# A change to a kernel

A Trainium2 kernel in Tile. Each change is traced through the code before it is run; then its result is given, and at the end why.

## The inputs

From the reference program:

~~~python
D_MODEL = 1024
BATCH = 1
SEQ = 2048
DEPTH = 1
HEAD_DIM = 64
SB_HEADS = 8
SB_WIDTH = SB_HEADS * HEAD_DIM
DIFF_HEADS = 4
DIFF_QK_WIDTH = DIFF_HEADS * 2 * HEAD_DIM
DIFF_V_DIM = 2 * HEAD_DIM
DIFF_WIDTH = DIFF_HEADS * DIFF_V_DIM
BLOCK_Q = 128
NORM_EPS = 1e-6
SPLIT_SIZES = (SB_WIDTH, SB_WIDTH, SB_WIDTH, SB_WIDTH,
               DIFF_QK_WIDTH, DIFF_QK_WIDTH, DIFF_WIDTH, DIFF_WIDTH,
               D_MODEL, D_MODEL)
IN_COLS = sum(SPLIT_SIZES)
kernel_name = "stickbreak_diffattn_gated_hybrid"
_drawn_inputs = setup_inputs
def setup_inputs(seed: int = 0) -> dict:
    key = jax.random.key(seed)
    ks = jax.random.split(key, 14)
    f32 = jnp.float32
    nrm = lambda k, shape, s: jax.random.normal(k, shape, f32) * s
    return {
        "x": nrm(ks[0], (BATCH, SEQ, D_MODEL), 1.0),
        "pre_norm_g": 1.0 + nrm(ks[1], (DEPTH, D_MODEL), 0.02),
        "w_in": nrm(ks[2], (DEPTH, D_MODEL, IN_COLS), D_MODEL ** -0.5),
        "b_gate": nrm(ks[3], (DEPTH, 2 * D_MODEL), 0.02),
        "lambda_q1": nrm(ks[4], (DEPTH, HEAD_DIM), 0.1),
        "lambda_k1": nrm(ks[5], (DEPTH, HEAD_DIM), 0.1),
        "lambda_q2": nrm(ks[6], (DEPTH, HEAD_DIM), 0.1),
        "lambda_k2": nrm(ks[7], (DEPTH, HEAD_DIM), 0.1),
        "subln_g": 1.0 + nrm(ks[8], (DEPTH, DIFF_V_DIM), 0.02),
        "w_o_sb": nrm(ks[9], (DEPTH, SB_WIDTH, D_MODEL), SB_WIDTH ** -0.5),
        "w_o_diff": nrm(ks[10], (DEPTH, DIFF_WIDTH, D_MODEL), DIFF_WIDTH ** -0.5),
        "w_out": nrm(ks[11], (DEPTH, D_MODEL, D_MODEL), D_MODEL ** -0.5),
        "post_norm_g": 1.0 + nrm(ks[12], (DEPTH, D_MODEL), 0.02),
    }
def setup_inputs(seed=0):
    import zlib
    import numpy as np
    out = dict(_drawn_inputs(seed))
    spreads = {}
    factors = {'b_gate': 8.0,
     'lambda_k1': 3.14,
     'lambda_q2': 3.304,
     'subln_g': 4.951,
     'post_norm_g': 4.086}
    for name, (base, spread) in spreads.items():
        noise = np.random.default_rng([zlib.crc32(name.encode()), seed]).standard_normal(out[name].shape)
        drawn = base * np.exp(spread * noise) if base else spread * noise
        out[name] = __import__('jax').numpy.asarray(drawn.astype(out[name].dtype))
    for name, factor in factors.items():
        out[name] = (out[name] * factor).astype(out[name].dtype)
    return out
~~~

## The kernel

This version passes the check below. Parts that the changes do not touch are left out, as marked.

~~~python
from contextlib import ExitStack
import concourse.bass as bass
import concourse.tile as tile
from concourse import mybir
from concourse.masks import make_identity
from concourse._compat import with_exitstack
F32 = mybir.dt.float32
F32R = mybir.dt.float32r
BF16 = mybir.dt.bfloat16
F16 = mybir.dt.float16
I32 = mybir.dt.int32
AF = mybir.ActivationFunctionType
ALU = mybir.AluOpType
AX = mybir.AxisListType
PSUM = bass.MemoryType.PSUM
DRAM = bass.MemoryType.DRAM
P = 128
S = 2048
DM = 1024
NC = DM // P
HALF = 1024
CH = 512
CQ = 256
NPAIR = 4
NDIFF = 4
EPS = 1e-6
LATER = 150
# ... lines 28 to 37 stand in the diff
SIDES = ((2, 2, 2, 2, 2, 2, 2, 6), (1, 1, 1, 2, 3, 3, 4, 5))
SCALE = 0.125
LAMBDA_INIT = 0.2
SLOPES = [2.0 ** (-8.0 * (h + 1) / NDIFF) for h in range(NDIFF)]
BIG = 1e30
OFF = dict(sb_q=0, sb_k=512, sb_v=1024, sb_z=1536, df_q=2048, df_k=2560, df_v=3072, df_z=3584, g=4096)
def key_chunks(L):
    out = []
    for c in range(0, L, HALF):
        end = min(L, c + HALF)
        while c < end:
            rest = end - c
            w = rest - 256 if CH < rest < CH + 256 else min(CH, rest)
# ... lines 51 to 59 stand in the diff
    hpool = ctx.enter_context(tc.tile_pool(name="hpool", bufs=2))
    small = ctx.enter_context(tc.tile_pool(name="small", bufs=2))
    psS = ctx.enter_context(tc.tile_pool(name="psS", bufs=3, space=PSUM))
# ... lines 63 to 95 stand in the diff
        for _ in range(3):
            nc.vector.tensor_mul(t, yf, yf)
            nc.vector.scalar_tensor_tensor(t, t, -0.5, v, ALU.mult, ALU.mult)
            nc.vector.scalar_tensor_tensor(yf, t, 1.5, yf, ALU.add, ALU.mult)
        return yf
    class lane:
# ... lines 102 to 110 stand in the diff
        nc.sync.dma_start(raw, src)
        nc.gpsimd.tensor_scalar(hi, raw, 1.0, 0.0, ALU.mult, ALU.add)
# ... lines 113 to 157 stand in the diff
        nc.scalar.activation(ls[:, 2:4], ls[:, 0:2], AF.Sigmoid)
        nc.scalar.activation(ls[:, 4:6], ls[:, 0:2], AF.Sigmoid, scale=-1.0)
        nc.vector.reciprocal(ls[:, 4:6], ls[:, 4:6])
        nc.vector.tensor_mul(ls[:, 2:4], ls[:, 2:4], ls[:, 4:6])
        nc.vector.tensor_sub(neglam, ls[:, 3:4], ls[:, 2:3])
        nc.vector.tensor_scalar_add(neglam, neglam, -LAMBDA_INIT)
# ... lines 164 to 170 stand in the diff
            rs = slice(t0 + r * P, t0 + (r + 1) * P)
            if tags[r] == "row":
                xt = [T([P, CH], F32, f"x_{hf}_{gl}_{r}{m}", "row") for m in range(2)]
                for m in range(2):
                    nc.sync.dma_start(xt[m], x2[rs, m * CH:(m + 1) * CH])
                parts = xt
            else:
                whole = T([P, DM], F32, f"x_{hf}_{gl}_{r}", tags[r])
                nc.sync.dma_start(whole, x2[rs, :])
                xt, parts = [whole], [whole[:, m * CH:(m + 1) * CH] for m in range(2)]
            for m in range(2):
                part, total = parts[m], ss[:, 4 * m + r:4 * m + r + 1]
                if first and m:
                    nc.vector.tensor_tensor_reduce(sqs[m], part, part, scale=1.0, scalar=0.0, op0=ALU.mult, op1=ALU.add, accum_out=total)
                else:
# ... lines 186 to 192 stand in the diff
            for k, (xt, _) in enumerate(xs[r2]):
                for t in xt:
                    if first and k == 0:
                        nc.scalar.activation(t, t, AF.Copy, scale=rstd[:, k:k + 1])
                    else:
# ... lines 198 to 210 stand in the diff
            nc.scalar.activation(hh[:, c, :], ps, AF.Copy, scale=gpre[:, c:c + 1])
# ... lines 212 to 218 stand in the diff
    def with_first(hf, tiles, store, tag, name):
        out_ = []
        for i, (t, d) in enumerate(zip(tiles, store)):
# ... lines 222 to 229 left out
    def proj_k(st, col, hf, idx, name):
# ... lines 231 to 233 left out
        for gl in range(2):
            ps = proj_ps(w, hf, gl, f"{name}_ps{gl}")
# ... lines 236 to 246 left out
        for gl in range(2):
# ... lines 248 to 261 left out
        ps = proj_ps(w, hf, gl, name)
        sg = T([P, CH], F32, f"{name}_sg", "dv")
        nc.scalar.activation(sg, ps, AF.Sigmoid)
        zs = T([P, CH], F32, f"{name}_zs", "zs")
        nc.vector.tensor_mul(zs, ps, sg)
        return zs
    def side(hf):
# ... lines 269 to 275 left out
        def g(k):
            w = load_w(OFF["g"] + k * P, f"g{hf}{k}_w")
            for gl in range(2):
                t0 = hf * HALF + gl * CH
                ps = proj_ps(w, hf, gl, f"g{hf}{k}{gl}")
                zs = T([P, CH], F32, f"g{hf}{k}{gl}_s", "zs")
# ... lines 282 to 285 left out
    def sb_project(p, hf):
        n = f"s{hf}{p}"
        st = {}
        def v():
            w = load_w(OFF["sb_v"] + p * P, f"{n}v_w")
            V = [T([P, 8, P], F32R, f"{n}v_{hd}", "V") for hd in range(2)]
            for gl in range(2):
                ps = proj_ps(w, hf, gl, f"{n}v_ps{gl}")
                vt = T([P, CH], F32, f"{n}vt{gl}", "vt")
                nc.scalar.activation(vt, ps, AF.Copy)
                dv = T([P, CH], F32, f"{n}dv{gl}", "dv")
# ... lines 297 to 303 stand in the diff
                b0 = gl * 4
                for hd in range(2):
                    hi, lo = (slice(0, 64), slice(64, 128)) if hd == 0 else (slice(64, 128), slice(0, 64))
                    src = pt[:, :, hd * 64:(hd + 1) * 64]
# ... lines 308 to 312 left out
        def z():
            w = load_w(OFF["sb_z"] + p * P, f"{n}z_w")
            for gl in range(2):
                t0 = hf * HALF + gl * CH
                zs = proj_z(hf, gl, w, f"{n}z{gl}")
# ... lines 318 to 320 left out
    def store_u(u, idx, t0, name):
# ... lines 322 to 325 left out
        copy(uh_dram[idx][:, t0:t0 + CH], uh)
        copy(ul_dram[idx][:, t0:t0 + CH], ul)
# ... lines 328 to 338 stand in the diff
            for r in range(4):
# ... lines 340 to 348 stand in the diff
                nc.gpsimd.tensor_scalar(g, b, -1.0, 1.0, ALU.mult, ALU.add)
                init = 0.0 if kc == G else prev[r][:, 0:1]
                nc.vector.tensor_tensor_scan(g[:, ::-1], g[:, ::-1], b[:, ::-1], init, ALU.mult, ALU.subtract)
# ... lines 352 to 360 stand in the diff
                if m0 < c0:
                    nc.gpsimd.memset(hi[:, m0:c0].bitcast(F32), 0.0)
                    nc.gpsimd.memset(lo[:, m0:c0].bitcast(F32), 0.0)
                nc.scalar.activation(hi[:, c0:], pt[:, c0:], AF.Copy)
                nc.vector.tensor_sub(lo[:, c0:], pt[:, c0:], hi[:, c0:].bitcast(F32))
# ... lines 366 to 372 stand in the diff
        nc.vector.tensor_add(u[own], O[own], u[own])
    def sb_attend(p, hf, st):
        us = [T([P, CH], F32, f"u{hf}{p}{gl}", "u") for gl in range(2)]
        zs = zb_dram[p][:, hf * HALF:(hf + 1) * HALF]
# ... lines 377 to 383 left out
        for gl in range(2):
# ... lines 385 to 392 left out
    def df_project(d, hf):
        n = f"d{hf}{d}"
        st = {}
        def v():
            w = load_w(OFF["df_v"] + d * P, f"{n}v_w")
            V = [T([P, 8, P], F32R, f"{n}v_{e}", "V") for e in range(2)]
            for gl in range(2):
# ... lines 400 to 406 stand in the diff
                bs = slice(gl * 4, gl * 4 + 4)
                nc.scalar.activation(V[0][:, bs, :], pt, AF.Copy)
                nc.vector.tensor_sub(V[1][:, bs, :], pt, V[0][:, bs, :].bitcast(F32))
# ... lines 410 to 413 left out
    def df_row(d, hf, ii, st, bias, l1):
        n = f"f{hf}{d}"
        K, Q = st["K"], st["Q"]
        bm, bd = bias
# ... lines 418 to 429 stand in the diff
                b0 = S - P - P * i + c0
                own = P if ci == len(ck) - 1 else 0
                pieces = [(0, w - own, bm[:, b0:b0 + w - own], ci)] if w > own else []
# ... lines 433 to 437 left out
        for m in range(2):
            mx = mxs[m]
            if n_mx:
                nc.vector.tensor_reduce(mx[:, 5:6], mx[:, :n_mx], axis=AX.X, op=ALU.max)
# ... lines 442 to 448 stand in the diff
        if len(ck) > 1:
            nc.vector.tensor_reduce(l1[:, ii, :], sums[:, :, :len(ck)], axis=AX.X, op=ALU.add)
        nc.vector.reciprocal(l2, l1[:, ii, 1:2])
        nc.vector.scalar_tensor_tensor(l2, l1[:, ii, 0:1], l2, neglam, ALU.mult, ALU.mult)
        for k, (c, w) in enumerate(ck):
            nc.vector.scalar_tensor_tensor(rows[0][k][:, :w], rows[1][k][:, :w], l2, rows[0][k][:, :w], ALU.mult, ALU.add)
        return {(c + o) // P: rows[0][k][:, o:o + P] for k, (c, w) in enumerate(ck) for o in range(0, w, P)}
    def df_pair(d, hf, ii, st, rows, O):
        n = f"f{hf}{d}"
# ... lines 458 to 469 stand in the diff
                nc.gpsimd.memset(hi[:, 2 * P:3 * P].bitcast(F32), 0.0)
                nc.gpsimd.memset(lo[:, 2 * P:3 * P].bitcast(F32), 0.0)
            for cs in (slice(0, 2 * P), slice(3 * P, 4 * P)) if edge else (slice(0, CH),):
                nc.scalar.activation(hi[:, cs], pt[:, cs], AF.Copy)
                nc.vector.tensor_sub(lo[:, cs], pt[:, cs], hi[:, cs].bitcast(F32))
            for jj in range(2):
                j = j0 + jj
                vh, vl = (V[e][j // 8][:, j % 8, :] for e in range(2))
# ... lines 478 to 484 stand in the diff
        bd = T([P, P], BF16, f"{n}_bd", "bd")
        for k in range(4):
            bi = T([P, CH], I32, f"{n}_bi{k}", "row")
            nc.gpsimd.iota(bi, pattern=[[1, CH]], base=P - S + k * CH, channel_multiplier=-1)
            w = CH - k // 3 * P
# ... lines 490 to 501 stand in the diff
                if ii % 2:
                    df_pair(d, hf, ii, st, rows, O[:, (ii % 4 - 1) * P:(ii % 4 + 1) * P])
                    rows = []
# ... lines 505 to 525 stand in the diff
            store_u(u, 4 + d, t0, f"{n}us{gl}")
# ... lines 527 to 534 stand in the diff
                split_w(src, hi[:, c, :], lo[:, c, :], T([P, CH], F32, f"wo_raw{m}{c}", "Q"), nc.vector)
            tiles.append((hi, lo))
        return tiles
    def load_wout():
        out_ = []
# ... lines 540 to 546 stand in the diff
                        for h in range(2):
                            t = T([P, 2, CH], F32R, f"wt{m}{k}{e}{h}", "KV"[k])
                            parts[e][4 * k + 2 * h:4 * k + 2 * h + 2] = [t[:, c, :] for c in range(2)]
# ... lines 550 to 553 left out
    def load_u(q):
        t0 = q * CQ
        parts = []
# ... lines 557 to 562 left out
    def merge(q, wo):
        U = load_u(q)
        t0 = q * CQ
# ... lines 566 to 577 stand in the diff
                with lane(LATER):
                    mm3(ps[:, br, :], w, U, range(4 * br, 4 * br + 4))
# ... lines 580 to 583 left out
            nc.vector.tensor_sub(ml[db], gt[:, 0, :], mh[db].bitcast(F32))
        return mh, ml
    def finish(q, M, wt, pgb):
# ... lines 587 to 599 stand in the diff
                        nc.tensor.matmul(ps, M[a][c][:, tb * P:(tb + 1) * P], wt[m][b][c], start=i == 0, stop=i == 3 * NC - 1)
                        i += 1
                sq = T([P, CH], F32, f"osq{q}{tb}{m}", "vt")
                orow = T([P, CH], F32, f"or{q}{tb}{m}", "Tl")
                nc.scalar.activation(sq, ps, AF.Square, accum_out=ss[:, m:m + 1])
# ... lines 605 to 611 stand in the diff
            for m in range(2):
# ... lines 613 to 622 stand in the diff
        def do(f):
            count[f] = count.get(f, 0) + 1
# ... lines 625 to 635 left out
        for k, (hf, sb, i) in enumerate(heads):
# ... lines 637 to 642 left out
            fill, st2 = [], None
# ... lines 644 to 653 left out
            else:
                fill = mine[:-4] + [mine[-4], mine[-2]] * 2
            total = 8 * hf + 4.8 if sb else sum(range(8 * hf + 1, 8 * hf + 9))
# ... lines 657 to 663 stand in the diff
                    do(fill[done])
# ... lines 665 to 671 stand in the diff
                steps, st2 = project(*nxt)
                for f in steps[:2]:
# ... lines 674 to 682 left out
        wt = load_wout()
        pgb = [T([P, CH], F32, f"pgb{m}", "u") for m in range(2)]
        for m in range(2):
            nc.sync.dma_start(pgb[m], post_g[:, m * CH:(m + 1) * CH].to_broadcast((P, CH)))
        for q in range(S // CQ):
# ... lines 688 to 693 stand in the diff
    import numpy as _np
    import concourse.bacc as _bacc
    import concourse.tile as _tile
# ... lines 697 to 699 left out
    arrays, args = {}, []
    for name in _INS:
        a = _np.ascontiguousarray(inputs[name])
        arrays[f"in_{name}_dram"] = a
        args.append(nc.dram_tensor(f"in_{name}_dram", a.shape, _mybir.dt.from_np(a.dtype), kind="ExternalInput").ap())
    for i, (shape, dtype) in enumerate(_OUTS):
        dt = _mybir.dt.from_np(_np.dtype(dtype))
        args.append(nc.dram_tensor(f"out_{i}_dram", shape, dt, kind="ExternalOutput").ap())
# ... lines 708 to 712 left out
~~~

## The check

Each version is built for the chip and then run in the instruction-level simulator with its race detector on. The run must end, and the outputs must be finite and agree with the reference within bounds. A version can fail by a data race, a semaphore race, a deadlock, NaN or inf, wrong values, a read of memory that it has not written, or a refusal by the build. The simulator fills memory that was never written with NaN and refuses most reads of bytes that still belong to an earlier tile. Tile gives a tile its slot at its first write; tiles of one tag take their slots in the order in which the code first writes them, while other ready work may be reordered; a deadlock over slots is found when the kernel is built.

## Change 1, to the kernel above

~~~diff
--- before.py
+++ after.py
@@ -28,10 +28,7 @@
 LATER_AV = 50
 LATER_DF = 200
 LEAD = -1
-AHEAD = 2
-PACE = "S"
 ORDER = ("Skkvvqq", "kkvvSqq", "kkvvSzzqq")
-EACH = 4
 FBANKS = ("S", "T", "S", "T", "S", "O", "pj")
 HBANKS = (("S", "T"), ("S", "T"))
 XTAGS = (("V",) * 4, ("row",) * 4)
@@ -51,9 +48,241 @@
             out.append((c, w))
             c += w
     return out
+class Tile_:
+    def __init__(self, pool, tag, bufs, shape, dtype, name):
+        self.pool, self.tag, self.bufs, self.shape, self.dtype, self.name = pool, tag, bufs, tuple(shape), dtype, name
+        self.real, self.log, self.users, self.free = None, [], 0, None
+    def make(self):
+        if self.real is None:
+            kw = {"tag": self.tag} if self.tag else {}
+            if self.bufs:
+                kw["bufs"] = self.bufs
+            self.real = self.pool.tile(list(self.shape), self.dtype, name=self.name, **kw)
+        return self.real
+class View:
+    def __init__(self, tile_, path=(), box=None, dims=None):
+        self.tile, self.path = tile_, path
+        self.box = box if box is not None else tuple((0, n) for n in tile_.shape)
+        self.dims = dims if dims is not None else tuple(range(len(tile_.shape)))
+    @property
+    def shape(self):
+        return tuple(1 if d is None else self.box[d][1] - self.box[d][0] for d in self.dims)
+    def __getitem__(self, key):
+        key = key if isinstance(key, tuple) else (key,)
+        box, dims, at = list(self.box), [], 0
+        for k in key:
+            if k is None:
+                dims.append(None)
+                continue
+            d = self.dims[at]
+            at += 1
+            if d is None:
+                dims += [] if isinstance(k, int) else [None]
+                continue
+            lo, hi = box[d]
+            if isinstance(k, int):
+                box[d] = (lo + k, lo + k + 1)
+                continue
+            if k.step in (None, 1):
+                a, b, _ = k.indices(hi - lo)
+                box[d] = (lo + a, lo + b)
+            dims.append(d)
+        return View(self.tile, (*self.path, ("at", key)), tuple(box), (*dims, *self.dims[at:]))
+    def bitcast(self, dtype):
+        return View(self.tile, (*self.path, ("as", dtype)), self.box, self.dims)
+    def real(self):
+        r = self.tile.make()
+        for what, x in self.path:
+            r = r[x] if what == "at" else r.bitcast(x)
+        return r
+class Op:
+    __slots__ = ("n", "engine", "call", "args", "kw", "outs", "ins", "prio", "succ", "left", "ready", "new", "took", "lag", "start", "end", "weights")
+ENGINES = ("tensor", "scalar", "vector", "gpsimd", "sync")
+class Recorder:
+    def __init__(self, nc):
+        self.nc, self.ops, self.lane, self.fifo = nc, [], 0, {}
+        for e in ENGINES:
+            setattr(self, e, _Engine(self, e))
+    def tile(self, pool, shape, dtype, name, tag=None, bufs=None, depth=None):
+        t = Tile_(pool, tag, bufs, shape, dtype, name)
+        if depth:
+            t.free = self.fifo.setdefault((id(pool), tag), [depth, []])
+        return View(t)
+    def record(self, engine, call, args, kw):
+        o = Op()
+        o.n, o.engine, o.call, o.args, o.kw = len(self.ops), engine, call, args, kw
+        o.prio = o.n + self.lane
+        views = [a for a in args if isinstance(a, View)]
+        o.outs = [args[0]] if isinstance(args[0], View) else []
+        o.outs += [v for k, v in kw.items() if k == "accum_out"]
+        o.ins = [v for v in args[1:] if isinstance(v, View)] + [v for k, v in kw.items() if k != "accum_out" and isinstance(v, View)]
+        o.succ, o.left, o.ready, o.new = {}, 0, 0.0, []
+        before = {}
+        for views, write in ((o.ins, False), (o.outs, True)):
+            for v in views:
+                log = v.tile.log
+                for m, box, wrote in log:
+                    if (write or wrote) and m is not o and all(a < d and c < b for (a, b), (c, d) in zip(v.box, box)):
+                        before[m.n] = m
+        for views, write in ((o.ins, False), (o.outs, True)):
+            for v in views:
+                t = v.tile
+                if write:
+                    t.log = [x for x in t.log if not all(a <= c and d <= b for (a, b), (c, d) in zip(v.box, x[1]))]
+                t.log.append((o, v.box, write))
+        for m in before.values():
+            m.succ[o.n] = o
+        o.left = len(before)
+        for t in {v.tile for v in (*o.outs, *o.ins)}:
+            if not t.users:
+                o.new.append(t)
+                if t.free is not None:
+                    t.free[1].append(t)
+            t.users += 1
+        o.took, o.lag = cost(o)
+        o.weights = o.call == "transpose"
+        self.ops.append(o)
+        return o
+class _Engine:
+    def __init__(self, rec, name):
+        self.rec, self.name = rec, name
+    def __getattr__(self, call):
+        return lambda *args, **kw: self.rec.record(self.name, call, args, kw)
+def cost(o):
+    v = o.outs[0] if o.outs else o.ins[0]
+    n = 1
+    for k in (o.ins[0] if o.call in ("tensor_reduce",) else v).shape[1:]:
+        n *= k
+    if o.engine == "tensor":
+        t = 109.0 if o.call == "transpose" else 5 + 0.4415 * max(n, 256)
+        return t, n / 2.4 + 215
+    if o.engine == "scalar":
+        t = 70 + 0.833 * n + (90 if any(isinstance(o.kw.get(k), View) for k in ("scale", "bias")) else 0)
+        extra = 190 if "accum_out" in o.kw else 0
+        return t + extra, t + extra + 110
+    if o.engine == "vector":
+        if o.call == "tensor_tensor_scan":
+            t = 60 + 2.4 * n
+        elif o.call in ("tensor_scalar", "tensor_scalar_mul", "tensor_scalar_add", "tensor_copy", "memset"):
+            t = 110 + 0.7 * n
+        elif o.call == "tensor_tensor_reduce":
+            t = 150 + 1.06 * n
+        else:
+            t = 80 + 1.09 * n
+        return t, t + 80
+    if o.engine == "gpsimd":
+        t = {"tensor_tensor": 130 + 2.4 * n, "tensor_sub": 130 + 2.4 * n, "tensor_add": 130 + 2.4 * n, "memset": 180 + 0.2 * n}.get(o.call, 150 + 1.0 * n)
+        return t, t + 60
+    size = 4.0 * 128 * n
+    return 70.0, 2100 + size / 150
+HOP = 60.0
+STATIONARY = 100.0
+SLACK = 150.0
+def plan(rec):
+    import heapq
+    now, order = 0.0, []
+    free = dict.fromkeys(ENGINES, 0.0)
+    waiting = {e: [] for e in ENGINES}
+    ripe = {e: [] for e in ENGINES}
+    events, n_event = [], 0
+    dma = 0.0
+    live = {}
+    blocked = {}
+    def can_take(o):
+        for t in o.new:
+            q = t.free
+            if q is None or t.real == "held":
+                continue
+            if q[1][0] is not t or q[0] <= 0:
+                return q
+        return None
+    def offer(o):
+        heapq.heappush(waiting[o.engine], (o.ready, o.n, o))
+    for o in rec.ops:
+        if not o.left:
+            offer(o)
+    done = 0
+    while done < len(rec.ops):
+        progress = False
+        for e in ENGINES:
+            if free[e] > now:
+                continue
+            w, r = waiting[e], ripe[e]
+            while w and w[0][0] <= now:
+                _, _, o = heapq.heappop(w)
+                heapq.heappush(r, (o.prio, o.n, o))
+            put_back, took = [], None
+            while r:
+                x = heapq.heappop(r)
+                q = can_take(x[2])
+                if q is None:
+                    took = x[2]
+                    break
+                blocked.setdefault(id(q), (q, []))[1].append(x)
+            if took is None:
+                continue
+            o = took
+            progress = True
+            o.start, free[e] = now, now + o.took
+            if e == "sync":
+                dma = max(dma, now) + (o.lag - 2100) * 0.6
+                o.end = dma + 2100
+            else:
+                o.end = now + o.lag
+            order.append(o)
+            done += 1
+            for t in o.new:
+                if t.free is not None:
+                    assert t.free[1].pop(0) is t
+                    t.free[0] -= 1
+                    wake(blocked, t.free, ripe, heapq)
+            for s in o.succ.values():
+                if s.engine == e and e != "sync":
+                    at = now + o.took
+                else:
+                    at = o.end + HOP + (SLACK if s.engine == "tensor" else 0)
+                    if s.engine == "tensor" and s.call == "transpose":
+                        at += STATIONARY
+                s.ready = max(s.ready, at)
+                s.left -= 1
+                if not s.left:
+                    offer(s)
+                    heapq.heappush(events, s.ready)
+            for t in {v.tile for v in (*o.outs, *o.ins)}:
+                t.users -= 1
+                live[t] = max(live.get(t, 0.0), o.end)
+                if not t.users and t.free is not None:
+                    n_event += 1
+                    heapq.heappush(events, live[t] + HOP)
+                    heapq.heappush(blocked.setdefault("ends", []), (live[t] + HOP, n_event, t.free))
+            heapq.heappush(events, free[e])
+        if progress:
+            continue
+        assert events, stuck(blocked)
+        now = max(now, heapq.heappop(events))
+        ends = blocked.get("ends", [])
+        while ends and ends[0][0] <= now:
+            q = heapq.heappop(ends)[2]
+            q[0] += 1
+            wake(blocked, q, ripe, heapq)
+    return order
+def stuck(blocked):
+    return [(q[1][0].tag, q[0], q[1][0].name, [x[2].outs[0].tile.name for x in xs][:4]) for k, (q, xs) in ((k, v) for k, v in blocked.items() if k != "ends")]
+def wake(blocked, q, ripe, heapq):
+    for x in blocked.pop(id(q), (q, []))[1]:
+        heapq.heappush(ripe[x[2].engine], x)
+def issue(rec, tc, order):
+    last = {}
+    def real(a):
+        return a.real() if isinstance(a, View) else a
+    for o in order:
+        i = getattr(getattr(rec.nc, o.engine), o.call)(*map(real, o.args), **{k: real(v) for k, v in o.kw.items()}).ins
+        if o.engine in last:
+            tc.add_manual_dep(i, last[o.engine], mybir.DependencyInfo(mybir.DependencyClass.NoSync, mybir.DependencyReason.DATA), reason="plan")
+        last[o.engine] = i.name
 @with_exitstack
 def hybrid_layer(ctx: ExitStack, tc: tile.TileContext, x, pre_g, w_in, b_gate, lq1, lk1, lq2, lk2, subln_g, w_o_sb, w_o_df, w_out, post_g, out):
-    nc = tc.nc
+    rec = nc = Recorder(tc.nc)
     x2, out2, w2 = x[0], out[0], w_in[0]
     const = ctx.enter_context(tc.tile_pool(name="const", bufs=1))
     dram = ctx.enter_context(tc.tile_pool(name="dram", bufs=1, space=DRAM))
@@ -63,33 +292,30 @@
     psT = ctx.enter_context(tc.tile_pool(name="psT", bufs=2, space=PSUM))
     psO = ctx.enter_context(tc.tile_pool(name="psO", bufs=1, space=PSUM))
     psP = ctx.enter_context(tc.tile_pool(name="psP", bufs=2, space=PSUM))
+    def pooled(pool, depth):
+        return lambda shape, dt, name, tag: rec.tile(pool, shape, dt, name, tag, depth=depth)
+    hp, sm, tS, tT, tO, tP = pooled(hpool, 2), pooled(small, 2), pooled(psS, 3), pooled(psT, 2), pooled(psO, 1), pooled(psP, 2)
     ident = const.tile([P, P], F32, name="ident")
-    make_identity(nc, ident)
-    tc.cur_priority += 1000
-    gpre = const.tile([P, NC], F32, name="gpre")
-    bg = const.tile([P, 16], F32, name="bg")
-    sg08 = const.tile([P, 1], F32, name="sg08")
-    with nc.allow_non_contiguous_dma(reason="small vectors"):
-        with tc.high_priority():
-            nc.sync.dma_start(gpre, pre_g[0].rearrange("(c p) -> p c", p=P))
+    make_identity(tc.nc, ident)
+    gpre, bg, sg08, neglam, vcarry = (rec.tile(const, [P, n], F32, name) for name, n in (("gpre", NC), ("bg", 16), ("sg08", 1), ("neglam", 1), ("vcarry", NPAIR)))
+    ctx.enter_context(tc.nc.allow_non_contiguous_dma(reason="small vectors"))
+    nc.sync.dma_start(gpre, pre_g[0].rearrange("(c p) -> p c", p=P))
+    k_dram = [rec.tile(dram, [P, HALF], F32R, f"k_dram{i}") for i in range(16)]
+    v_dram = [rec.tile(dram, [P, 8, P], F32R, f"v_dram{i}") for i in range(8)]
+    vd_dram = [rec.tile(dram, [P, 8, P], F32R, f"vd_dram{i}") for i in range(2 * NDIFF)]
+    zb_dram = [rec.tile(dram, [P, S], F32, f"zb_dram{i}") for i in range(NPAIR)]
+    z_dram = [rec.tile(dram, [P, S], F32, f"z_dram{i}") for i in range(NDIFF)]
+    g_dram = [rec.tile(dram, [P, S], F32, f"g_dram{i}") for i in range(16)]
+    uh_dram = [rec.tile(dram, [P, S], F32R, f"uh_dram{i}") for i in range(8)]
+    ul_dram = [rec.tile(dram, [P, S], F32R, f"ul_dram{i}") for i in range(8)]
+    def load_constants():
         nc.sync.dma_start(bg, b_gate[0].rearrange("(c p) -> p c", p=P))
         nc.sync.dma_start(sg08, subln_g[0].rearrange("(p o) -> p o", o=1))
-    nc.vector.tensor_scalar_mul(sg08, sg08, 1.0 - LAMBDA_INIT)
-    neglam = const.tile([P, 1], F32, name="neglam")
-    tc.cur_priority -= 1000
-    k_dram = [dram.tile([P, HALF], F32R, name=f"k_dram{i}") for i in range(16)]
-    v_dram = [dram.tile([P, 8, P], F32R, name=f"v_dram{i}") for i in range(8)]
-    vd_dram = [dram.tile([P, 8, P], F32R, name=f"vd_dram{i}") for i in range(2 * NDIFF)]
-    zb_dram = [dram.tile([P, S], F32, name=f"zb_dram{i}") for i in range(NPAIR)]
-    z_dram = [dram.tile([P, S], F32, name=f"z_dram{i}") for i in range(NDIFF)]
-    g_dram = [dram.tile([P, S], F32, name=f"g_dram{i}") for i in range(16)]
-    uh_dram = [dram.tile([P, S], F32R, name=f"uh_dram{i}") for i in range(8)]
-    ul_dram = [dram.tile([P, S], F32R, name=f"ul_dram{i}") for i in range(8)]
-    vcarry = const.tile([P, NPAIR], F32, name="vcarry")
-    nc.vector.memset(vcarry, 0.0)
+        nc.vector.tensor_scalar_mul(sg08, sg08, 1.0 - LAMBDA_INIT)
+        nc.vector.memset(vcarry, 0.0)
     def rsqrt(v, n, name):
-        y = small.tile([P, 8], I32, name=f"{name}_y", tag="rs_y")[:, :n]
-        t = small.tile([P, 8], F32, name=f"{name}_t", tag="rs_t")[:, :n]
+        y = sm([P, 8], I32, name=f"{name}_y", tag="rs_y")[:, :n]
+        t = sm([P, 8], F32, name=f"{name}_t", tag="rs_t")[:, :n]
         nc.vector.tensor_scalar(y, v.bitcast(I32), 1, None, ALU.logical_shift_right)
         nc.vector.tensor_scalar(y, y, -1.0, 1597463007.0, ALU.mult, ALU.add)
         yf = y.bitcast(F32)
@@ -102,9 +328,9 @@
         def __init__(self, off):
             self.off = off
         def __enter__(self):
-            tc.cur_priority = tc.cur_priority + self.off
+            rec.lane += self.off
         def __exit__(self, *e):
-            tc.cur_priority = tc.cur_priority - self.off
+            rec.lane -= self.off
     def copy(dst, src):
         nc.sync.dma_start(dst.bitcast(F32), src.bitcast(F32))
     def split_w(src, hi, lo, raw, engine):
@@ -113,45 +339,32 @@
         engine.tensor_sub(lo, raw, hi.bitcast(F32))
     ULO = nc.gpsimd
     WLO = nc.gpsimd
-    early_w = {}
-    pace = {"fill": [], "att": []}
-    def mark(kind, ins):
-        if kind in PACE:
-            pace["att"].append(ins.ins)
-    def pace_products():
-        fill, att = pace["fill"], pace["att"]
-        for f in range(0, len(fill), EACH):
-            ins, seen = fill[f]
-            at = min(len(att) * f // len(fill) - AHEAD, seen - 1)
-            if at >= 0:
-                tc.add_manual_dep(ins, att[at].name, mybir.DependencyInfo(mybir.DependencyClass.NoSync, mybir.DependencyReason.DATA), reason="pace")
-        fill.clear()
-        att.clear()
+    early_w, wp = {}, None
     def load_w(col, name):
         if col in early_w:
             return early_w.pop(col)
-        hi = wpool.tile([P, 8, P], F32R, name=f"{name}_hi", tag="w_hi")
-        lo = wpool.tile([P, 8, P], F32R, name=f"{name}_lo", tag="w_lo")
+        hi = wp([P, 8, P], F32R, name=f"{name}_hi", tag="w_hi")
+        lo = wp([P, 8, P], F32R, name=f"{name}_lo", tag="w_lo")
         src = w2[:, col:col + P].rearrange("(c p) n -> p c n", p=P)
         for k in range(2):
             cs = slice(4 * k, 4 * k + 4)
-            split_w(src[:, cs, :], hi[:, cs, :], lo[:, cs, :], wpool.tile([P, 4, P], F32, name=f"{name}_raw{k}", tag="raw"), WLO)
+            split_w(src[:, cs, :], hi[:, cs, :], lo[:, cs, :], wp([P, 4, P], F32, name=f"{name}_raw{k}", tag="raw"), WLO)
         return hi, lo
     def mm3(ps, w, r, cs):
         n, last = 0, 3 * len(cs) - 1
         for c in cs:
             for a, b in ((w[0], r[0]), (w[0], r[1]), (w[1], r[0])):
-                pace["fill"].append((nc.tensor.matmul(ps, a[:, c, :], b[c], start=n == 0, stop=n == last).ins, len(pace["att"])))
+                nc.tensor.matmul(ps, a[:, c, :], b[c], start=n == 0, stop=n == last)
                 n += 1
-    BUFS = {"K": 6, "V": 6, "Q": 8, "row": 16, "Th": 2, "Tl": 3, "vt": 1, "dv": 1, "zs": 2, "u": 2, "bm": 1, "bd": 1}
+    BUFS = {"K": 6, "V": 6, "Q": 8, "row": 12, "rb": 4, "Th": 2, "Tl": 3, "vt": 1, "dv": 1, "zs": 2, "u": 2, "bm": 1, "bd": 1}
     apool = None
     def T(shape, dt, name, tag):
-        return apool.tile(shape, dt, name=name, tag=tag, bufs=BUFS[tag])
+        return rec.tile(apool, shape, dt, name, tag, BUFS[tag], BUFS[tag])
     def load_lambda():
         lv = T([P, 4, 64], F32, "lv", "vt")
         for i, a in enumerate((lq1, lk1, lq2, lk2)):
             nc.sync.dma_start(lv[:, i, :], a.to_broadcast((P, 64)))
-        ls = small.tile([P, 8], F32, name="ls", tag="rs_t")
+        ls = sm([P, 8], F32, name="ls", tag="rs_t")
         lscr = T([P, 64], F32, "lscr", "dv")
         for i in range(2):
             nc.vector.tensor_tensor_reduce(lscr, lv[:, 2 * i, :], lv[:, 2 * i + 1, :], scale=1.0, scalar=0.0, op0=ALU.mult, op1=ALU.add, accum_out=ls[:, i:i + 1])
@@ -164,7 +377,7 @@
     hT = {}
     def load_x(hf, gl, tags, first=False):
         t0 = hf * HALF + gl * CH
-        ss = small.tile([P, 8], F32, name=f"xss_{hf}_{gl}", tag="xss")
+        ss = sm([P, 8], F32, name=f"xss_{hf}_{gl}", tag="xss")
         xs = []
         sqs = [T([P, CH], F32, f"xsq_{hf}_{gl}_{m}", ("vt", "dv")[m]) for m in range(2)]
         for r in range(4):
@@ -186,7 +399,7 @@
                     nc.scalar.activation(sqs[m], part, AF.Square, accum_out=total)
             xs.append((xt, parts))
         for r2 in (slice(0, 2), slice(2, 4)):
-            v = small.tile([P, 2], F32, name=f"xv_{hf}_{gl}_{r2.start}", tag="xv")
+            v = sm([P, 2], F32, name=f"xv_{hf}_{gl}_{r2.start}", tag="xv")
             nc.vector.tensor_add(v, ss[:, r2], ss[:, 4 + r2.start:4 + r2.stop])
             nc.vector.tensor_scalar(v, v, 1.0 / DM, EPS, ALU.mult, ALU.add)
             rstd = rsqrt(v, 2, f"xr_{hf}_{gl}_{r2.start}")
@@ -198,13 +411,12 @@
                         nc.vector.tensor_scalar_mul(t, t, rstd[:, k:k + 1])
         return [parts for _, parts in xs]
     def build_h(hf, gl, xs):
-        hh = hpool.tile([P, NC, CH], F32R, name=f"hh_{hf}_{gl}", tag="hh")
-        hl = hpool.tile([P, NC, CH], F32R, name=f"hl_{hf}_{gl}", tag="hl")
+        hh = hp([P, NC, CH], F32R, name=f"hh_{hf}_{gl}", tag="hh")
+        hl = hp([P, NC, CH], F32R, name=f"hl_{hf}_{gl}", tag="hl")
         for c in range(NC):
             banks = FBANKS if hf == 0 and gl == 0 else HBANKS[hf]
             tag = banks[c % len(banks)]
-            pool = {"pj": psP, "S": psS, "T": psT, "O": psO}[tag]
-            ps = pool.tile([P, CH], F32, name=f"hps_{hf}_{gl}_{c}", tag=tag)
+            ps = {"pj": tP, "S": tS, "T": tT, "O": tO}[tag]([P, CH], F32, name=f"hps_{hf}_{gl}_{c}", tag=tag)
             with lane(LATER):
                 for r in range(4):
                     nc.tensor.transpose(ps[:, r * P:(r + 1) * P], xs[r][c // 4][:, c % 4 * P:(c % 4 + 1) * P], ident)
@@ -212,7 +424,7 @@
             nc.vector.scalar_tensor_tensor(hl[:, c, :], ps, gpre[:, c:c + 1], hh[:, c, :].bitcast(F32), ALU.mult, ALU.subtract)
         hT[hf, gl] = [[t[:, c, :] for c in range(NC)] for t in (hh, hl)]
     def proj_ps(w, hf, gl, name):
-        ps = psP.tile([P, CH], F32, name=name, tag="pj")
+        ps = tP([P, CH], F32, name=name, tag="pj")
         with lane(LATER):
             mm3(ps, w, hT[hf, gl], range(NC))
         return ps
@@ -297,7 +509,7 @@
                 nc.vector.tensor_sub(dv[:, 0:1], vcarry[:, p:p + 1], vt[:, 0:1])
                 nc.vector.tensor_sub(dv[:, 1:], vt[:, 0:CH - 1], vt[:, 1:])
                 nc.vector.tensor_copy(vcarry[:, p:p + 1], vt[:, CH - 1:])
-                pt = psP.tile([P, 4, P], F32, name=f"{n}vps{gl}", tag="pj")
+                pt = tP([P, 4, P], F32, name=f"{n}vps{gl}", tag="pj")
                 with lane(LATER):
                     for b in range(4):
                         nc.tensor.transpose(pt[:, b, :], dv[:, b * P:(b + 1) * P], ident)
@@ -328,11 +540,11 @@
     def qk(ps, K, q, qs, c0, ww):
         ks = K[c0 // HALF][:, c0 % HALF:c0 % HALF + ww]
         nc.tensor.matmul(ps[:, :ww], q[0][:, qs], ks, start=True, stop=False)
-        mark("S", nc.tensor.matmul(ps[:, :ww], q[1][:, qs], ks, start=False, stop=True))
+        nc.tensor.matmul(ps[:, :ww], q[1][:, qs], ks, start=False, stop=True)
     def sb_group(p, hf, hd, gl, K, V, q, u):
         n = f"a{hf}{p}{hd}{gl}"
         G = 2 * hf + gl
-        O = psO.tile([P, CH], F32, name=f"{n}_O", tag="O")
+        O = tO([P, CH], F32, name=f"{n}_O", tag="O")
         prev = None
         for kc in range(G, -1, -1):
             R = [T([P, CH], F32, f"{n}_R{kc}{r}", "row") for r in range(4)]
@@ -340,9 +552,9 @@
                 w = P * (r + 1) if kc == G else CH
                 ww = max(w, 256)
                 qs = slice(r * P, (r + 1) * P)
-                ps = psS.tile([P, CH], F32, name=f"{n}_S{kc}{r}", tag="S")
+                ps = tS([P, CH], F32, name=f"{n}_S{kc}{r}", tag="S")
                 qk(ps, K, q, qs, kc * CH, ww)
-                b, g = T([P, CH], F32, f"{n}_b{kc}{r}", "row")[:, :w], R[r][:, :w]
+                b, g = T([P, CH], F32, f"{n}_b{kc}{r}", "rb")[:, :w], R[r][:, :w]
                 nc.scalar.activation(b, ps[:, :w], AF.Sigmoid, scale=SCALE)
                 if kc == G:
                     nc.gpsimd.affine_select(b[:, qs], b[:, qs], pattern=[[-1, P]], compare_op=ALU.is_gt, fill=0.0, base=0, channel_multiplier=1)
@@ -352,9 +564,9 @@
             prev = R
             for j in range(4):
                 r0 = j if kc == G else 0
-                pt = psT.tile([P, CH], F32, name=f"{n}_T{kc}{j}", tag="T")
+                pt = tT([P, CH], F32, name=f"{n}_T{kc}{j}", tag="T")
                 for r in range(r0, 4):
-                    mark("T", nc.tensor.transpose(pt[:, r * P:(r + 1) * P], R[r][:, j * P:(j + 1) * P], ident))
+                    nc.tensor.transpose(pt[:, r * P:(r + 1) * P], R[r][:, j * P:(j + 1) * P], ident)
                 hi = T([P, CH], F32R, f"{n}_h{kc}{j}", "Th")
                 lo = T([P, CH], F32R, f"{n}_l{kc}{j}", "Tl")
                 c0, m0 = r0 * P, min(r0 * P, 256)
@@ -366,7 +578,7 @@
                 lhs = V[kc // 2][:, (kc % 2) * 4 + j, :]
                 with lane(LATER_AV):
                     nc.tensor.matmul(O[:, m0:], lhs, hi[:, m0:], start=kc == G and j == 0, stop=False)
-                    mark("O", nc.tensor.matmul(O[:, m0:], lhs, lo[:, m0:], start=False, stop=kc == 0 and j == 3))
+                    nc.tensor.matmul(O[:, m0:], lhs, lo[:, m0:], start=False, stop=kc == 0 and j == 3)
             yield 0.7 if kc == G else 1
         own, other = (slice(0, 64), slice(64, 128)) if hd == 0 else (slice(64, 128), slice(0, 64))
         nc.scalar.activation(u[own], O[other], AF.Copy)
@@ -400,7 +612,7 @@
                 ps = proj_ps(w, hf, gl, f"{n}v_ps{gl}")
                 vt = T([P, CH], F32, f"{n}vt{gl}", "vt")
                 nc.scalar.activation(vt, ps, AF.Copy)
-                pt = psP.tile([P, 4, P], F32, name=f"{n}vps{gl}", tag="pj")
+                pt = tP([P, 4, P], F32, name=f"{n}vps{gl}", tag="pj")
                 with lane(LATER):
                     for b in range(4):
                         nc.tensor.transpose(pt[:, b, :], vt[:, b * P:(b + 1) * P], ident)
@@ -418,12 +630,12 @@
         i = 8 * hf + ii
         L = P * (i + 1)
         gl, qs = ii // 4, slice((ii % 4) * P, (ii % 4 + 1) * P)
-        l2 = small.tile([P, 1], F32, name=f"{n}_l2_{ii}", tag="dl2")
-        mxs = [small.tile([P, 8], F32, name=f"{n}_mx{m}_{ii}", tag="mx") for m in range(2)]
+        l2 = sm([P, 1], F32, name=f"{n}_l2_{ii}", tag="dl2")
+        mxs = [sm([P, 8], F32, name=f"{n}_mx{m}_{ii}", tag="mx") for m in range(2)]
         ck = key_chunks(L)
-        rows = [[T([P, CH], F32, f"{n}_row{m}{k}_{ii}", "row") for k in range(len(ck))] for m in range(2)]
+        rows = [[T([P, CH], F32, f"{n}_row{m}{k}_{ii}", ("row", "rb")[m]) for k in range(len(ck))] for m in range(2)]
         for ci, (c0, w) in enumerate(ck):
-            pss = [psS.tile([P, CH], F32, name=f"{n}_S{ii}{m}{ci}", tag="S") for m in range(2)]
+            pss = [tS([P, CH], F32, name=f"{n}_S{ii}{m}{ci}", tag="S") for m in range(2)]
             for m in range(2):
                 qk(pss[m], K[m], Q[m][gl], qs, c0, max(w, 256))
             for m in range(2):
@@ -442,7 +654,7 @@
                 nc.vector.tensor_scalar(mx[:, 7:8], mx[:, 5:6], mx[:, 6:7], -1.0, ALU.max, ALU.mult)
             else:
                 nc.vector.tensor_scalar(mx[:, 7:8], mx[:, 6:7], -1.0, None, ALU.mult)
-        sums = small.tile([P, 2, 4], F32, name=f"{n}_sums_{ii}", tag="dsums") if len(ck) > 1 else l1[:, ii, :, None]
+        sums = sm([P, 2, 4], F32, name=f"{n}_sums_{ii}", tag="dsums") if len(ck) > 1 else l1[:, ii, :, None]
         for k, (c, w) in enumerate(ck):
             for m in range(2):
                 nc.scalar.activation(rows[m][k][:, :w], rows[m][k][:, :w], AF.Exp, bias=mxs[m][:, 7:8], accum_out=sums[:, m, k:k + 1])
@@ -458,12 +670,12 @@
         V = st["V"]
         i = 8 * hf + ii
         for j0 in range(0, i, 2):
-            pt = psT.tile([P, CH], F32, name=f"{n}_T{ii}{j0}", tag="T")
+            pt = tT([P, CH], F32, name=f"{n}_T{ii}{j0}", tag="T")
             edge = j0 + 1 == i
             for jj in range(2):
                 for b in range(2):
                     if not (edge and jj == 1 and b == 0):
-                        mark("T", nc.tensor.transpose(pt[:, (2 * jj + b) * P:(2 * jj + b + 1) * P], rows[b][j0 + jj], ident))
+                        nc.tensor.transpose(pt[:, (2 * jj + b) * P:(2 * jj + b + 1) * P], rows[b][j0 + jj], ident)
             hi = T([P, CH], F32R, f"{n}_h{ii}{j0}", "Th")
             lo = T([P, CH], F32R, f"{n}_l{ii}{j0}", "Tl")
             if edge:
@@ -478,7 +690,7 @@
                 ms = slice(2 * jj * P, 2 * (jj + 1) * P)
                 for e, (a, r) in enumerate(((vh, hi), (vh, lo), (vl, hi))):
                     with lane(LATER_DF):
-                        mark("O", nc.tensor.matmul(O, a, r[:, ms], start=j == 0 and e == 0, stop=j == i and e == 2))
+                        nc.tensor.matmul(O, a, r[:, ms], start=j == 0 and e == 0, stop=j == i and e == 2)
     def df_attend(d, hf, st):
         n = f"f{hf}{d}"
         bm = T([P, S - P], F16, f"{n}_bm", "bm")
@@ -490,12 +702,12 @@
             nc.gpsimd.tensor_scalar(bm[:, k * CH:k * CH + w], bi[:, :w], SLOPES[d], 0.0, ALU.mult, ALU.add)
         nc.gpsimd.tensor_scalar(bd, bi[:, CH - P:], SLOPES[d], 0.0, ALU.mult, ALU.add)
         nc.gpsimd.affine_select(bd, bd, pattern=[[-1, P]], compare_op=ALU.is_ge, fill=-BIG, base=0, channel_multiplier=1)
-        l1 = small.tile([P, 8, 2], F32, name=f"{n}_l1", tag="dl1")
+        l1 = sm([P, 8, 2], F32, name=f"{n}_l1", tag="dl1")
         for gl in range(2):
             t0 = hf * HALF + gl * CH
             u = T([P, CH], F32, f"{n}_u{gl}", "u")
             nc.sync.dma_start(u, z_dram[d][:, t0:t0 + CH])
-            O = psO.tile([P, CH], F32, name=f"{n}_O{gl}", tag="O")
+            O = tO([P, CH], F32, name=f"{n}_O{gl}", tag="O")
             rows = []
             for ii in range(4 * gl, 4 * gl + 4):
                 rows.append(df_row(d, hf, ii, st, (bm, bd), l1))
@@ -505,21 +717,21 @@
                 yield 8 * hf + ii + 1
             ot = T([P, CH], F32, f"{n}_ot{gl}", "vt")
             nc.scalar.activation(ot, O, AF.Copy)
-            po = psT.tile([P, CH], F32, name=f"{n}_UO{gl}", tag="T")
-            ss = small.tile([P, 4], F32, name=f"{n}_ss{gl}", tag="dss")
+            po = tT([P, CH], F32, name=f"{n}_UO{gl}", tag="T")
+            ss = sm([P, 4], F32, name=f"{n}_ss{gl}", tag="dss")
             for b in range(4):
                 nc.tensor.transpose(po[:, b * P:(b + 1) * P], ot[:, b * P:(b + 1) * P], ident)
             o = T([P, CH], F32, f"{n}_o{gl}", "dv")
             for b in range(4):
                 nc.scalar.activation(o[:, b * P:(b + 1) * P], po[:, b * P:(b + 1) * P], AF.Square, accum_out=ss[:, b:b + 1])
-            v = small.tile([P, 4], F32, name=f"{n}_v{gl}", tag="dv_")
+            v = sm([P, 4], F32, name=f"{n}_v{gl}", tag="dv_")
             nc.vector.tensor_mul(v, l1[:, 4 * gl:4 * gl + 4, 0], l1[:, 4 * gl:4 * gl + 4, 0])
             nc.vector.tensor_scalar_mul(v, v, EPS)
             nc.vector.scalar_tensor_tensor(v, ss, 1.0 / P, v, ALU.mult, ALU.add)
             rstd = rsqrt(v, 4, f"{n}_r{gl}")
             for b in range(4):
                 nc.vector.tensor_scalar_mul(o[:, b * P:(b + 1) * P], po[:, b * P:(b + 1) * P], rstd[:, b:b + 1])
-            pt = psT.tile([P, CH], F32, name=f"{n}_UT{gl}", tag="T")
+            pt = tT([P, CH], F32, name=f"{n}_UT{gl}", tag="T")
             for b in range(4):
                 nc.tensor.transpose(pt[:, b * P:(b + 1) * P], o[:, b * P:(b + 1) * P], ident)
             nc.vector.scalar_tensor_tensor(u, pt, sg08, u, ALU.mult, ALU.mult)
@@ -527,8 +739,8 @@
     def load_wo():
         tiles = []
         for m in range(2):
-            lo = hpool.tile([P, NC, CH], F32R, name=f"wol{m}", tag="hl")
-            hi = hpool.tile([P, NC, CH], F32R, name=f"woh{m}", tag="hh")
+            lo = hp([P, NC, CH], F32R, name=f"wol{m}", tag="hl")
+            hi = hp([P, NC, CH], F32R, name=f"woh{m}", tag="hh")
             cs = slice(m * CH, (m + 1) * CH)
             for c in range(NC):
                 src = (w_o_sb, w_o_df)[c // 4][0][(c % 4) * P:(c % 4 + 1) * P, cs]
@@ -540,7 +752,7 @@
         for m in range(2):
             parts = [[None] * NC, [None] * NC]
             if m:
-                parts = [[T([P, CH], F32R, f"wt{m}{e}{c}", "row") for c in range(NC)] for e in range(2)]
+                parts = [[T([P, CH], F32R, f"wt{m}{e}{c}", "rb" if e and c % 2 else "row") for c in range(NC)] for e in range(2)]
             else:
                 for k in range(2):
                     for e in (1, 0):
@@ -566,12 +778,12 @@
         if q % 2:
             mh, ml = ([T([P, 2, CQ], F32R, f"m{q}{part}{k}", "Q") for k in range(4)] for part in range(2))
         else:
-            mh, ml = ([wpool.tile([P, 4, CQ], F32R, name=f"m{q}{part}{k}", tag=("w_hi", "w_lo")[part]) for k in range(2)] for part in range(2))
+            mh, ml = ([wp([P, 4, CQ], F32R, name=f"m{q}{part}{k}", tag=("w_hi", "w_lo")[part]) for k in range(2)] for part in range(2))
         mh, ml = ([t[:, c, :] for t in ts_ for c in range(t.shape[1])] for ts_ in (mh, ml))
         for db in range(8):
             n = f"y{q}{db}"
             w = [t[:, :, (db % 4) * P:(db % 4 + 1) * P] for t in wo[db // 4]]
-            ps = psP.tile([P, 2, CQ], F32, name=n, tag="pj")
+            ps = tP([P, 2, CQ], F32, name=n, tag="pj")
             gt = T([P, 2, CQ], F32, f"{n}g", "zs")
             for br in range(2):
                 nc.sync.dma_start(gt[:, br, :], g_dram[8 * br + db][:, t0:t0 + CQ])
@@ -587,13 +799,13 @@
         t0 = q * CQ
         for tb in range(CQ // P):
             rs = slice(t0 + tb * P, t0 + (tb + 1) * P)
-            ss = small.tile([P, 2], F32, name=f"oss{q}{tb}", tag="oss")
+            ss = sm([P, 2], F32, name=f"oss{q}{tb}", tag="oss")
             xrs, ors = [], []
             for m in range(2):
                 cs = slice(m * CH, (m + 1) * CH)
                 xr = T([P, CH], F32, f"xr{q}{tb}{m}", "Th")
                 nc.sync.dma_start(xr, x2[rs, cs])
-                ps = psS.tile([P, CH], F32, name=f"o{q}{tb}{m}", tag="S")
+                ps = tS([P, CH], F32, name=f"o{q}{tb}{m}", tag="S")
                 i = 0
                 for c in range(NC):
                     for a, b in ((0, 0), (0, 1), (1, 0)):
@@ -605,7 +817,7 @@
                 nc.vector.tensor_mul(orow, ps, pgb[m])
                 xrs.append(xr)
                 ors.append(orow)
-            v = small.tile([P, 1], F32, name=f"ov{q}{tb}", tag="ov")
+            v = sm([P, 1], F32, name=f"ov{q}{tb}", tag="ov")
             nc.vector.tensor_add(v, ss[:, 0:1], ss[:, 1:2])
             nc.vector.tensor_scalar(v, v, 1.0 / DM, EPS, ALU.mult, ALU.add)
             rstd = rsqrt(v, 1, f"orr{q}{tb}")
@@ -613,10 +825,12 @@
                 nc.vector.scalar_tensor_tensor(xrs[m], ors[m], rstd, xrs[m], ALU.mult, ALU.add)
                 nc.sync.dma_start(out2[rs, m * CH:(m + 1) * CH], xrs[m])
     with tc.tile_pool(name="wpool", bufs=2, reuse_waits="tile") as wpool, tc.tile_pool(name="att", bufs=1, reuse_waits="tile") as apool:
+        wp = pooled(wpool, 2)
         xs = [load_x(0, 0, XTAGS[0], True)]
         for c in (OFF["sb_q"], OFF["sb_k"]):
             early_w[c] = load_w(c, f"first_w{c}")
         build_h(0, 0, xs[0])
+        load_constants()
         xs.append(load_x(0, 1, XTAGS[1]))
         heads = [(hf, sb, i) for hf in range(2) for sb in (1, 0) for i in range(4)]
         project = lambda hf, sb, i: (sb_project if sb else df_project)(i, hf)
@@ -657,7 +871,6 @@
             n_fill, done, at = len(fill), 0, 0.0
             if turn:
                 x0 = load_x(1, 0, XTAGS[0])
-            pace["fill"].clear()
             for w in (sb_attend if sb else df_attend)(i, hf, st):
                 at += w
                 while done < n_fill and done < LEAD + n_fill * at / total:
@@ -665,7 +878,6 @@
                     done += 1
             for f in fill[done:]:
                 do(f)
-            pace_products()
             if turn:
                 assert not sides
                 build_h(1, 0, x0)
@@ -688,6 +900,7 @@
             M2 = merge(q + 1, wo) if q + 1 < S // CQ else None
             finish(q, M, wt, pgb)
             M = M2
+        issue(rec, tc, plan(rec))
 _INS = ["x", "pre_norm_g", "w_in", "b_gate", "lambda_q1", "lambda_k1", "lambda_q2", "lambda_k2", "subln_g", "w_o_sb", "w_o_diff", "w_out", "post_norm_g"]
 _OUTS = [((1, 2048, 1024), "float32")]
 def kernel(**inputs):
~~~

### Trace

1. The hunks in order.
   - Constants: AHEAD, PACE and EACH go.
   - New code: `Tile_`, `View`, `Op`, `Recorder`, `cost`, `plan`, `issue`. Instructions are recorded, ordered by a model, then emitted with a NoSync chain per engine.
   - `nc` becomes the recorder. Pools get depths: hpool 2, small 2, S 3, T 2, O 1, pj 2, wpool 2, and BUFS for `T`.
   - Constants become recorded tiles. `load_constants` is called after the first `build_h`.
   - `lane` shifts `rec.lane`; pacing goes.
   - "row" goes from 16 to 12 and "rb" of 4 appears, used for b in `sb_group`, `rows[1]` in `df_row`, and part of `wt1`.
   - All PSUM and small tiles go through `tS`, `tT`, `tO`, `tP`, `sm`, `hp`, `wp`.
   - `issue(rec, tc, plan(rec))` stands at the end, inside the pools' `with`.

2. Space for row/rb: 12 + 4 = 16 slots of [128, 512] 4-byte elements, as before. Demand for `wt` m=1 is 16 tiles: e=1 with odd c gives 4 in rb, the other 12 in row. That fits exactly. For `df_row`, `key_chunks` yields at most 4 chunks (1920 gives 512, 512, 512, 384), so rb needs 4, and row needs 8 for two rows kept for a pair. Closed by those counts.

3. New names and writers. `gpre` is written by its DMA, recorded before `build_h` reads it. `vcarry` and `sg08` are written in `load_constants`, recorded before the heads. `neglam` is written in `load_lambda`, whose call is in a left-out line. `ident` is a real tile outside the recorder; its write by `make_identity` is emitted before `issue`, so Tile orders it. `wp` is None at first, but is set before the first `load_w`. No unwritten read is visible here.

4. View arithmetic. `g[:, ::-1]` leaves the box unchanged, as `k.step` is -1, so overlap uses the whole width. `l1[:, ii, :, None]` gives dims (0, 2, None); `sums[:, m, k:k+1]` then indexes dim 2 by m and keeps None. Both are sound. `accum_out` is treated as an output, `scale` and `bias` as inputs.

5. How does the planner order instructions into one tile? In `record`, an edge is added only where boxes overlap: `all(a < d and c < b for ...)`. Slot taking is attached only to the first recorded user: `if not t.users: o.new.append(t)`. `can_take` loops `for t in o.new`, so a later user of the tile is never tested. Question: can a later user of a tile be picked before the first user has taken a slot? It would need an operation with no edge from the first one.

6. Transposes are exactly that. In `build_h`, `nc.tensor.transpose(ps[:, r * P:(r + 1) * P], xs[r]..., ident)` writes columns 0:128, 128:256, 256:384 and 384:512 for r = 0..3. The four boxes are disjoint, so there is no edge among them. `ident` is not a View, so it adds none. Only r=0 carries `o.new = [ps]`.

7. First `build_h(0, 0)` by hand. `FBANKS = ("S", "T", "S", "T", "S", "O", "pj")` is indexed by `c % 7`, so c=0, 2, 4 and 7 all use "S", whose depth is 3. Tile c=7 therefore needs a slot released by c=0, 2 or 4. Each of those is released only after its `activation` and `scalar_tensor_tensor` read the whole `ps`, hence after its transposes r=0..3.

8. When do the inputs become ready? `load_x` handles r = 0, 1, then r = 2, 3. For the first pair, r=0 is scaled on scalar and r=1 on vector (`if first and k == 0`). XTAGS[0] is "V", so a tile is [128, 1024]. By `cost`, scalar takes 70 + 853 + 90 = 1013 and vector 110 + 717 = 827. The second pair waits for its own `v`, then `rsqrt` (two plus nine vector operations), then another scaling of about 827 or 1013. The second pair's small vector chain is some 13 operations near 80 to 120 each, and can run partly early if its sums are ready; its scaling still follows the first pair's on the same engines.

9. The planner on PE. Suppose r=1 is ready and r=2 is not. PE has no projection to do, since `hT[0, 0]` does not exist yet. It picks by priority among ripe operations: the transposes of row block 1 for c = 0..7, 109 each, 872 in all. Row r=2 on scalar arrives a full 1013 after r=0's scaling, row r=3 on vector 827 after r=1's. So c=7, r=1 is at least likely to be taken before c=0 receives r=3. It has `o.new == []`, so no slot test stops it. Its r=0 sibling sits in `blocked` because `q[0] <= 0`.

10. Correction to the margin in step 9: 872 against an 827 gap is close for one row block, since r=0 transposes share PE too and r=2 ready first would have lower n for c=0. A surer place is wanted. `sb_group` with kc < G gives it: `r0 = 0`, and every pt_j, j = 0..3, has transposes r = 0..3 from `R[r]`. `R[r]` comes from `tensor_tensor_scan` on vector, costing 60 + 2.4*512, about 1290 per r, while a transpose costs 109.

11. Run it, G=1, kc=0. R[0] ready: pt0 r0 and pt1 r0 take the two T slots; pt2 r0 finds `q[0] <= 0` and blocks; pt3 r0 blocks as not the head. R[1] ready: pt0 r1, pt1 r1, then pt2 r1 and pt3 r1, all with empty `new`, all below the filler's priority (n + 150 for `LATER`). They need 436, well within 1290, so they precede pt0 r2. Even one filler matmul between (at most about 231) changes nothing.

12. What does `issue` make of that? pt2 r1 calls `make()`, and its write is the third T tile's first write, with `bufs=2`. Its slot must come from pt0 or pt1. Their release needs their evacuation, which needs pt0 r2/r3 and pt1 r2/r3. Those are later in the PE order, and `tc.add_manual_dep(i, last[o.engine], ...)` chains each PE instruction after the one before it. So pt2 r1 waits for the release of pt0, pt0 r2 waits behind pt2 r1: a cycle. Nothing in the scheduler can swap them past the explicit chain.

13. Is there a guard elsewhere? `t.real == "held"` is never set by any printed line. `assert t.free[1].pop(0) is t` passes, because only first users pop. The planner thus finishes with an order that violates the slot limit.

14. Remaining places. `merge` puts two accumulation groups in one bank, `ps[:, br, :]`, with no edge between them; by n br=0 goes first, and interleaving is only possible, not shown. Edge lists for matmul chains into one box stay ordered by write-write overlap.

15. Weighing: the slot cycle in step 12 recurs in every off-diagonal block, and the first `build_h` may meet it sooner. Possible wrong sums in `merge` rank below. The forecast is a deadlock over PSUM slots found when the kernel is built.

Verdict before the run: it deadlocks (chance of passing: 10 in 100).

### Result

The version deadlocked.

~~~text
DeadlockException: Deadlock detected!
Tile xsq_0_0_0_130 (needed by I-131, InstActivation from kernel.py::279) is waiting for a slot of tag 'vt' of pool 'att' (bufs=1); all of that tag's slots are held by lv_125.
If the tiles on a line above must be live at the same time, raise bufs= for their tag or give some of them another tag.
  line 921, in kernel: with _tile.TileContext(nc, schedule_with_timeline_sim=True) as tc:
~~~

## Trying a fix

Step 5 found it: disjoint writers escape the slot test. Of `lv`'s four DMAs only the first is tested, so a later one creates lv_125 before I-131's xsq_0_0_0_130; vt has bufs=1. Every FIFO tile needs testing. Matmul groups on disjoint columns (step 14, also `df_pair`) need edges.

~~~diff
--- before.py
+++ after.py
@@ -52,5 +52,5 @@
     def __init__(self, pool, tag, bufs, shape, dtype, name):
         self.pool, self.tag, self.bufs, self.shape, self.dtype, self.name = pool, tag, bufs, tuple(shape), dtype, name
-        self.real, self.log, self.users, self.free = None, [], 0, None
+        self.real, self.log, self.users, self.free, self.held = None, [], 0, None, False
     def make(self):
         if self.real is None:
@@ -123,5 +123,6 @@
                 log = v.tile.log
                 for m, box, wrote in log:
-                    if (write or wrote) and m is not o and all(a < d and c < b for (a, b), (c, d) in zip(v.box, box)):
+                    group = write and wrote and call == m.call == "matmul"
+                    if (write or wrote) and m is not o and (group or all(a < d and c < b for (a, b), (c, d) in zip(v.box, box))):
                         before[m.n] = m
         for views, write in ((o.ins, False), (o.outs, True)):
@@ -135,7 +136,7 @@
         o.left = len(before)
         for t in {v.tile for v in (*o.outs, *o.ins)}:
-            if not t.users:
+            if t.free is not None:
                 o.new.append(t)
-                if t.free is not None:
+                if not t.users:
                     t.free[1].append(t)
             t.users += 1
@@ -192,5 +193,5 @@
         for t in o.new:
             q = t.free
-            if q is None or t.real == "held":
+            if t.held:
                 continue
             if q[1][0] is not t or q[0] <= 0:
@@ -233,5 +234,6 @@
             done += 1
             for t in o.new:
-                if t.free is not None:
+                if not t.held:
+                    t.held = True
                     assert t.free[1].pop(0) is t
                     t.free[0] -= 1
~~~

Whichever writer is picked first now needs its tile at the queue's head and a free slot, then marks it held. A slot returns only after the last recorded user, so the emitted order respects every depth. Queues keep recorded order, so the planner should not stick. The added edges point backwards and keep accumulation groups whole. The remaining risk is a later fault that the early deadlock hid, in left-out lines or in the view handling. Chance of passing: 77 in 100.

The patched version passed the check.

The run confirms that testing each depth-limited tile at whichever use is picked first lets the build and the check finish; the patched version was not run on a chip. The patch cures the fault. The call of `load_lambda` is left out, but every line of `hybrid_layer` that runs before the first `load_x` makes its `xsq` tiles, `def` lines apart, is printed and none of them calls it, so `lv` is recorded after `xsq_0_0_0`. The matmul-group edges were not tested alone, so their need is not proven; they give up interleaving of groups within one tile.

## Why change 1 failed

Deciding rule, from the code: a planned slot order holds only if no user of a tile is emitted before one that has passed the slot test. `issue` then fixes that order within each engine by NoSync edges. Before the change Tile did the scheduling; `pace_products` only held some filler matmuls behind attention matmuls, and no planned order of whole engines was imposed.

On a chip. The build stops while the instructions are being ordered, so no program exists and nothing reaches a chip.

The trace in hindsight. Step 5 decided it: later users of a tile skip the slot test. The outcome and the faulty lines were right, but the tile that failed was missed.

Step 15 is false in "a deadlock over PSUM slots": the tag named is an SBUF tag with one slot, and the loads of `lv` were never traced.

The transpose cycles of steps 9 to 12 were not shown by a run; their sums (872, 1013, 827, 436, about 1290) recount correctly. In the patched version any of the four transposes may claim the slot, but none goes before the tile has one, so these cycles are gone too.

Step 3 left the call of `load_lambda` to unseen lines. The possible interleaving in `merge` of step 14 is not settled by the failure. The patched version orders each matmul of a tile behind the earlier recorded ones, so its planner can no longer produce it; whether it would have occurred was not tested.

To carry over. When a kernel's own planner assigns slots and then fixes engine order, look for tiles filled in disjoint pieces, DMA loads included, and check that no piece can be emitted before the tile has claimed its slot. Start with tags of one slot.
